# A change to a kernel

A Trainium2 kernel in raw Bass. Each change is traced through the code before it is run; then its result is given, and at the end why.

## The inputs

From the reference program:

~~~python
D_MODEL = 1024
BATCH = 1
SEQ = 512
DEPTH = 1
HEAD_DIM = 64
NSA_HEADS = D_MODEL // (2 * HEAD_DIM)
NSA_KV_GROUPS = max(1, NSA_HEADS // 4)
NSA_HPG = NSA_HEADS // NSA_KV_GROUPS
NSA_CMP_LEN = 32
NSA_CMP_STRIDE = 16
NSA_CMP_HID = 128
NSA_SEL_BLOCK = 64
NSA_SEL_TOP = 16
NSA_WINDOW = 512
NSA_Q_CHUNK = 64
MOBA_HEADS = D_MODEL // (2 * HEAD_DIM)
MOBA_BLOCK = 256
MOBA_TOP = 3
MOBA_Q_CHUNK = 32
N_EXPERTS = 32
TOP_K = 4
D_FF = 1024
SWIGLU_LIMIT = 7.0
SWIGLU_ALPHA = 1.702
MOE_BLOCK = 128
EPS = 1e-6
NEG = -1e30
FORCE_SCORE = 1e4
NSA_W = NSA_HEADS * HEAD_DIM
NSA_KV_W = NSA_KV_GROUPS * HEAD_DIM
MOBA_W = MOBA_HEADS * HEAD_DIM
MIX_W = NSA_W + MOBA_W
IN_WIDTHS = (NSA_W, NSA_KV_W, NSA_KV_W, NSA_KV_W, NSA_KV_W, NSA_KV_W, NSA_KV_W,
             3 * NSA_HEADS, MOBA_W, MOBA_W, MOBA_W)
IN_W = sum(IN_WIDTHS)
_gather_blocks = jax.vmap(jax.vmap(lambda blocks, idx: blocks[idx]))
MIX_WIDTH = D_MODEL
DA_HEADS = 4
DA_QK_DIM = 64
DA_V_DIM = 2 * DA_QK_DIM
def setup_inputs(seed=0):
    out = dict(first_inputs(seed))
    for name, value in second_inputs(seed + 1).items():
        if name != "x":
            out[name + "_2"] = value
    return out
def setup_inputs(seed=0):
    import zlib
    import numpy as np
    out = dict(_drawn_inputs(seed))
    spreads = {}
    factors = {'ada_b': 3.011,
     'ln1_g': 8.0,
     'ln2_g': 4.075,
     'nsa_q_gain': 8.0,
     'nsa_k_gain': 8.0,
     'nsa_cmp_pos': 3.671,
     'moba_q_gain': 8.0,
     'moba_k_gain': 8.0,
     'router_b': 4.09,
     'exp_b1': 8.0,
     'exp_b2': 8.0,
     'norm_w_2': 3.894,
     'q_norm_w_2': 8.0,
     'k_norm_w_2': 8.0,
     'lambda_q1_2': 8.0,
     'lambda_k1_2': 8.0,
     'lambda_q2_2': 5.86,
     'lambda_k2_2': 4.655,
     'subln_w_2': 8.0}
    for name, (base, spread) in spreads.items():
        noise = np.random.default_rng([zlib.crc32(name.encode()), seed]).standard_normal(out[name].shape)
        drawn = base * np.exp(spread * noise) if base else spread * noise
        out[name] = jnp.asarray(drawn.astype(out[name].dtype))
    for name, factor in factors.items():
        out[name] = (out[name] * factor).astype(out[name].dtype)
    return out
~~~

## The kernel

This version passes the check below. Parts that the changes do not touch are left out, as marked.

~~~python
from contextlib import ExitStack
import concourse.bass as bass
from concourse import mybir
F32 = mybir.dt.float32
I32 = mybir.dt.int32
U32 = mybir.dt.uint32
ALU = mybir.AluOpType
ACT = mybir.ActivationFunctionType
X = mybir.AxisListType.X
P = 128
S = 512
D = 1024
NT = S // P
ND = D // P
EPS = 1e-6
NEG = 1e30
HD = 64
# ... lines 18 to 23 left out
SLOTS = 12
SW = 256
FIRST_SLOT = 7
GENERAL_AT = 19
EMPTY = 16 * S
# ... lines 29 to 41 left out
    at, before = FIRST_SLOT, {}
    for name, part, n in plan:
        before[name, part] = at
# ... lines 45 to 47 left out
    after = [("w_in_2", i, 1) for i in (4, 5, 0, 1, 2, 3, *range(6, 14))] + [("w_out_2", i, 1) for i in range(4)]
    at = moe + SLOTS * NEXP
    for name, part, n in after:
        before[name, part] = at
# ... lines 52 to 62 left out
def two_block_layer(nc, x, vec_rows_in, misc_in, ada_w, w_in, nsa_cmp_pos, nsa_cmp_w1, nsa_cmp_w2, w_out, router_w,
# ... lines 64 to 70 left out
    h2_dram = nc.dram_tensor("h2_rows", (S, D), F32, kind="Internal").ap()
    y_dram = nc.dram_tensor("expert_sums", (S, D), F32, kind="Internal").ap()
    with ExitStack() as ctx:
        def sb(name, shape, dt=F32):
            return ctx.enter_context(nc.sbuf_tensor(name, shape, dt))
        def sem(name):
            return ctx.enter_context(nc.semaphore(name))
        bank = [ctx.enter_context(nc.psum_tensor(f"bank{i}", [P, 512], F32)) for i in range(8)]
        ring = sb("ring", [P, SLOTS, 8, SW])
        ringf = ring[:, :, :, :].rearrange("p s k c -> p (s k c)")
        resT = sb("resT", [P, ND, S])
        hT = sb("hT", [P, ND, S])
# ... lines 83 to 104 left out
        qkT = room(0, [8, S])
        vtok = room(4096, [NT, S])
        gtok = room(6144, [NT, S])
        OM = 8192
        omix = room(OM, [NT, D])
        x_rows = omix
        rows_out = omix
        BI = OM + 4096
        bias8 = room(BI, [HEADS, S])
        bias4 = room(BI, [4, 896])
        decay = room(BI, [4, 896])
        WK = BI + 4096
        work = room(WK, [4, S])
        biased = [work[:, 0, :], work[:, 1, :]]
        probT = [work[:, 2, :], work[:, 3, :]]
        p_nsa = qkT[:, 6, :]
        moba_p = [work[:, n, :] for n in range(4)] + [omix[:, n, 0:S] for n in range(4)]
        pair_pT = [omix[:, :, 512:1024], room(6144, [NT, S])]
        sq = [work[:, 0, :], work[:, 1, :]]
        rr = [work[:, 2, :], work[:, 3, :]]
# ... lines 125 to 127 left out
        cmp_pT = room(WK + 1024, [2, S])
        vc_diag = qkT[:, 6, :].rearrange("p (g c) -> p g c", g=2)
        ada_sum = (2 * [room(6144 + SW * n, [SW]) for n in range(8)] +
                   [omix[:, n // 2, 512 + SW * (n % 2):512 + SW * (n % 2 + 1)] for n in range(8)])
# ... lines 132 to 140 left out
        gate_part = room(OM + 3072, [S])
        kv_turned = [room(OM, [S]), room(OM + 512, [S])]
# ... lines 143 to 151 left out
        h_raw = room(OM, [ND, S])
        y_last, hot_last = u_in[:, 0, :], room(7168, [S])
        over_xg = hT[:, 0:2, :].rearrange("p a n -> p (a n)")
        over_xgT = hT[:, 2:4, :].rearrange("p a n -> p (a n)").rearrange("p (k q) -> p k q", q=CAP)
        over_onehot = hT[:, 4, :].rearrange("p (i q) -> p i q", q=CAP)
        over_meta = hT[:, 5, 0:4]
        over_actT = room(OM, [4, 8, QUAD])
        posmT = room(OM + 1024, [S], NEXP)
# ... lines 160 to 167 left out
        gatesT = room(7168, [S], NEXP)
        lgT = room(7168, [S])
        y_rows = [room(at, [D]) for at in (0, D, 2 * D, BI)]
        rw, rw_s, rw_p = (room(OM + 3072 + SW * n, [ND, NEXP]) for n in range(3))
        rw_sum, shift_lg = room(OM + 3840, [NEXP]), room(OM + 3872, [NEXP])
        sq4 = [work[:, n, :] for n in range(4)]
        sq_part = work[:, 0, :]
        b2_keep = room(OM, [D], NEXP)
        h2_rows = room(BI, [NT, D])
# ... lines 177 to 183 stand in the diff
        meta, part_of = room(WK + 256, [8]), room(WK + 272, [2, 4])
        *meta_r, over_meta_r = [room(WK + 1024 + 16 * n, [4, 4]) for n in range(5)]
        *dst_r, over_dst = [sb(f"dst_r{n}", [P, 2], U32) for n in range(5)]
        dst_f = sb("dst_f", [P, 4])
        repl = room(WK, [P])
        slot_row, slot_base = room(WK + 288, [3]), room(WK + 296, [3])
        empty_row, half_of = small[:, 48:49], small[:, 49:50]
        quad = sb("quad", [P, 1])
        tie_row, tie_col = sb("tie_row", [NEXP, NEXP]), sb("tie_col", [NEXP, 1])
# ... lines 193 to 204 left out
        mn = sb("mn", [P, 4])
        ls = sb("ls", [P, 4])
        cf = sb("cf", [P, 4])
        cs = sb("cs", [P, 4, 32])
        MISC = 4 * HD + P + 8 + NEXP
        misc = sb("misc", [P, MISC])
        lam_rows = misc[:, 0:4 * HD].rearrange("p (a b) -> p a b", b=HD)
        subln = misc[:, 4 * HD:4 * HD + P]
        ret_decays = misc[:, 4 * HD + P:4 * HD + P + 8]
# ... lines 214 to 219 stand in the diff
        junk = small[:, junk_c:junk_c + 1]
        row_ok = small[:, valid_c:valid_c + NT]
        a1, a2 = small[:, a1_c:a1_c + 8], small[:, a2_c:a2_c + 8]
        gain = small[:, g_c:g_c + 6]
        lam = small[:, lam_c:lam_c + 6]
        o_cell = small[:, o_c:o_c + 4]
        eps = small[:, eps_c:eps_c + 1]
        col32 = small[:, 62:63]
        da_over = small[:, 44:48]
# ... lines 229 to 254 left out
        mixT_t, mixT_ok, out_t, res_ok = sem("mixT_t"), sem("mixT_ok"), sem("out_t"), sem("res_ok")
# ... lines 256 to 270 left out
        places_in, repl_ok, perm_ok, turned_ok, order_ok = (
            sem(n) for n in ("places_in", "repl_ok", "perm_ok", "turned_ok", "order_ok"))
        waited_sp, waited_pe, waited_dve, waited_pool = (sem("waited_" + n) for n in ("sp", "pe", "dve", "pool"))
        exp_ok, over_in = sem("exp_ok"), sem("over_in")
        y_in = [sem(f"y_in{i}") for i in range(NT)]
        y_zero, turned = sem("y_zero"), sem("turned")
        y_used = sem("y_used")
        b2_t, b2_ok = sem("b2_t"), sem("b2_ok")
        hot_last_ok, y_last_ok = sem("hot_last_ok"), sem("y_last_ok")
        f_t, f_ok, f_out = sem("f_t"), sem("f_ok"), sem("f_out")
        g_dv, g_ac = sem("g_dv"), sem("g_ac")
        rt_s, rt_d, rt_o, rt_f = sem("rt_s"), sem("rt_d"), sem("rt_o"), sem("rt_f")
        rt_pv, rt_rd, rt_m = sem("rt_pv"), sem("rt_rd"), sem("rt_m")
        lgT_ok, lg_ok, sel_ok, gT_ok = sem("lgT_ok"), sem("lg_ok"), sem("sel_ok"), sem("gT_ok")
        CMP_BANK = (3, 4, 7, 5)
        C_LAID, C_CUBE, C_HID, C_SQ, C_KN, C_VD, C_KT, C_S, C_P, C_O = 1, 2, 3, 4, 5, 6, 7, 8, 10, 15
        def slot(n):
            return n % SLOTS
        def fill_of(n):
            return (n - slot(n)) // SLOTS + (0 if slot(n) < FIRST_SLOT else 1)
        def arrived(eng, name, part=0, slots=1):
            n = PLACE[name, part]
            for m in range(n, n + slots):
                eng.wait_ge(landed[slot(m)], 16 * fill_of(m))
        def chunk(name, part=0):
            return ring[:, slot(PLACE[name, part]), :, :]
# ... lines 297 to 302 left out
        nsa_jobs = [t_job("kv_cmp", 0, 0, qkT[:, 6, :]), t_job("kv_cmp", 0, P, qkT[:, 7, :])]
        nsa_jobs += [t_job("q_nsa", t // 2, P * (t % 2), qkT[:, t, :], 0) for t in range(4)]
        nsa_jobs += [dict(kind="G", how="sigmoid", dst=nsa_gate[:, :, :], name=None, g=None, scale=None)]
        nsa_jobs += [t_job("kv_slc", 0, 0, qkT[:, 4, :], 1),
                     v_job("kv_slc", 0, P, P, 0, vtok[:, :, 0:P])]
        nsa_jobs += [t_job("kv_win", 0, 0, qkT[:, 5, :], 1),
                     v_job("kv_win", 0, P, P, 0, vtok[:, :, P:2 * P])]
        moba_jobs = [t_job("q_moba", t // 2, P * (t % 2), qkT[:, t, :], 2) for t in range(4)]
        moba_jobs += [t_job("k_moba", t // 2, P * (t % 2), qkT[:, 4 + t, :], 3) for t in range(4)]
# ... lines 312 to 315 left out
        da_jobs = [t_job("w_in_2", t // 2, P * (t % 2), qkT[:, t, :], 4) for t in range(4)]
        da_jobs += [t_job("w_in_2", 2 + t // 2, P * (t % 2), qkT[:, 4 + t, :], 5) for t in range(4)]
        da_jobs = da_values + da_jobs
        da_jobs += [v_job("w_in_2", 6 + c, 0, SW, 2 * i, gtok[:, 2 * i:2 * i + 2, SW * c:SW * c + SW], "silu")
                    for c in range(2) for i in range(2)]
        ret_jobs = [t_job("w_in_2", 8, P * t, qkT[:, t, :], scale=HD ** -0.5) for t in range(2)]
        ret_jobs += [t_job("w_in_2", 9, P * t, qkT[:, 2 + t, :]) for t in range(2)]
        ret_jobs += [v_job("w_in_2", 10 + c, 0, SW, 2 * i, vtok[:, 2 * i:2 * i + 2, SW * c:SW * c + SW])
                     for c in range(2) for i in range(2)]
        ret_jobs += [v_job("w_in_2", 12 + c, 0, SW, 2 * i, gtok[:, 2 * i:2 * i + 2, SW * c:SW * c + SW], "silu")
# ... lines 326 to 337 left out
        def pe_project(pe, jobs, h0=None, after={}, half={}):
# ... lines 339 to 352 left out
            for j in jobs:
# ... lines 354 to 360 left out
                if j["kind"] == "T":
                    for k in range(ND):
# ... lines 363 to 365 left out
                        mm = pe.matmul(z[:, :], w, hT[:, k, :], start=(k == 0), stop=(k == ND - 1))
# ... lines 367 to 370 left out
                elif j["kind"] == "V":
                    wd = j["width"]
                    x = h_raw if j["how"] == "root" else hT
                    if j is da_values[0]:
                        pe.wait_ge(hs_ok, 3 * ND)
                    for n in range(S // wd):
# ... lines 377 to 383 left out
                        if n == 0 and j["at"] in half:
                            half[j["at"]]()
                else:
                    pe.wait_ge(gate_in, 17)
                    for k in range(ND):
                        c = k % 4
                        mm = pe.matmul(z[32 * c:32 * (c + 1), :], gate_all[:, 24 * k:24 * k + 32], hT[:, k, :],
# ... lines 391 to 445 left out
        def act_project(act, link, jobs, after={}):
            for j in jobs:
# ... lines 448 to 455 left out
                if j["how"] == "norm":
                    if j["norm_at"] >= 2:
                        act.wait_ge(z_free, n_done_before(ALL_JOBS, j["norm_at"] - 2))
                    act.activation(sq[j["norm_at"] % 2], z_bank(j)[:, :], ACT.Square).then_inc(z_sq, 1)
                    act.wait_ge(z_mean, j["norm_at"] + 1)
                    link(act.activation(job_r(j), mean_bank(j)[:, :], ACT.Ln, bias=eps))
                    act.activation(job_r(j), job_r(j), ACT.Exp, scale=-0.5).then_inc(z_r, 1)
# ... lines 463 to 466 left out
        def dve_project(dve, link, jobs, after={}):
            for j in jobs:
# ... lines 469 to 474 left out
                elif j["how"] == "root":
                    dve.wait_ge(z_done, j["at"] + 1)
                    root = row_root[:, j["i0"]:j["i0"] + 2].unsqueeze(2).to_broadcast([P, 2, SW])
# ... lines 478 to 493 left out
        for br in range(2):
            for i, h in [(i, h) for t in range(4) for i in range(NT) for h in (t, t + 4)]:
                    half = HD * (h // 4)
                    nsa_steps.append(dict(
                        q=qkT[half:half + HD, h % 4, i * P:(i + 1) * P], k=qkT[half:half + HD, 4 + br, 0:P * (i + 1)],
                        v=lambda kt, br=br: vtok[:, kt, P * br:P * br + P], vw=HD, v0=half,
                        bias=bias8[:, h, S - P * (i + 1):S], blocks=i + 1,
                        over=nsa_gate[:, i, 3 * h + br + 1:3 * h + br + 2], dst=omix[:, i, HD * h:HD * h + HD], add=True))
        for i, h in [(i, h) for t in range(4) for i in range(NT) for h in (2 * t, 2 * t + 1)]:
                half = HD * (h % 2)
                moba_steps.append(dict(
                    q=qkT[half:half + HD, h // 2, i * P:(i + 1) * P], k=qkT[half:half + HD, 4 + h // 2, 0:P * (i + 1)],
                    v=lambda kt, h=h: vtok[:, kt, P * (h // 2):P * (h // 2) + P], vw=HD, v0=half,
                    bias=bias8[:, h, S - P * (i + 1):S], blocks=i + 1,
                    i=i, half=h % 2))
        for h in range(4):
            for i in range(NT):
                da_steps.append(dict(
                    q=[qkT[HD * m:HD * m + HD, h, i * P:(i + 1) * P] for m in range(2)],
                    k=[qkT[HD * m:HD * m + HD, 4 + h, :] for m in range(2)],
                    v=lambda kt, h=h: vtok[:, kt, P * h:P * h + P],
                    bias=bias4[:, h, 384 - P * i:384 - P * i + S], dst=omix[:, i, P * h:P * h + P]))
# ... lines 516 to 559 left out
        def act_attend(act, steps):
# ... lines 561 to 567 left out
            for m, st in enumerate(steps):
# ... lines 569 to 574 left out
                act.activation(st["p"][:, 0:w], st["p"][:, 0:w], ACT.Exp, scale=-1.0,
                               bias=mn[:, n % 4:n % 4 + 1], accum_out=ls[:, n % 4:n % 4 + 1]).then_inc(s_exp, 1)
# ... lines 577 to 599 left out
        def dve_attend(dve, link, steps, beside=False):
# ... lines 601 to 616 left out
            for m in range(len(steps) + 3):
                if m < len(steps):
# ... lines 619 to 623 left out
                    dve.tensor_tensor_reduce(out=st["p"][:, 0:w], in0=bank[n % 3][:, 0:w], in1=st["bias"],
                                             scale=1.0, scalar=3e38, op0=ALU.add, op1=ALU.min,
                                             accum_out=mn[:, n % 4:n % 4 + 1]).then_inc(s_bias, 1)
# ... lines 627 to 632 left out
        def mixed_turned(pe, t):
            if t >= 2:
                pe.wait_ge(mixT_ok, t - 1)
            for i in range(NT):
                mm = pe.transpose(bank[6 + t % 2][:, i * P:(i + 1) * P], omix[:, i, t * P:(t + 1) * P], ident[:, :])
            mm.then_inc(mixT_t, 1)
        def pe_moba(pe):
# ... lines 640 to 651 left out
            def values(t):
# ... lines 653 to 655 left out
                for b in range(NT):
                    for h in range(2):
                        lanes = slice(HD * h, HD * (h + 1))
                        mm = pe.matmul(bank[6 + t % 2][lanes, P * b:S], vtok[:, b, P * t + HD * h:P * t + HD * (h + 1)],
                                       pair_pT[h][:, b, P * b:S], start=(b == 0), stop=(b == NT - 1), skip_group_check=True)
# ... lines 661 to 674 left out
        def act_moba(act):
            def mixed(t):
                act.wait_ge(mixT_t, t + 1)
                act.activation(hT[:, t, :], bank[6 + t % 2][:, :], ACT.Copy).then_inc(mixT_ok, 1)
            def copy(st):
# ... lines 680 to 683 left out
                act.activation(pair_pT[st["half"]][:, 0:i + 1, P * i:P * (i + 1)],
                               bank[4 + n % 2][:, 0:P * (i + 1)].rearrange("p (b q) -> p b q", q=P), ACT.Copy).then_inc(t_ok, 1)
            for m, st in enumerate(moba_steps):
# ... lines 687 to 693 left out
                act.activation(st["p"][:, 0:w], st["p"][:, 0:w], ACT.Exp, scale=-1.0,
                               bias=mn[:, n % 4:n % 4 + 1], accum_out=ls[:, n % 4:n % 4 + 1]).then_inc(s_exp, 1)
# ... lines 696 to 699 left out
        def dve_moba(dve, link):
# ... lines 701 to 706 left out
            def take(t):
                dve.wait_ge(o_done, O_NSA + PAIR * (t + 1))
                dve.tensor_copy(hT[:, 4 + t, :], bank[6 + t % 2][:, :]).then_inc(o_acc, PAIR)
            for m in range(len(moba_steps) + 2):
                if m < len(moba_steps):
# ... lines 712 to 720 left out
                    dve.tensor_tensor_reduce(out=st["p"][:, 0:w], in0=bank[n % 4][:, 0:w], in1=st["bias"],
                                             scale=1.0, scalar=3e38, op0=ALU.add, op1=ALU.min,
                                             accum_out=mn[:, n % 4:n % 4 + 1]).then_inc(s_bias, 1)
# ... lines 724 to 760 left out
        def da_exps(act, j):
            for m in range(2):
# ... lines 763 to 766 left out
                act.activation(da_p[j % 3][m], da_p[j % 3][m], ACT.Exp, scale=-1.0,
                               bias=mn[:, n % 4:n % 4 + 1], accum_out=ls[:, n % 4:n % 4 + 1]).then_inc(s_exp, 1)
# ... lines 769 to 779 left out
        def da_minima(dve, j):
            if j >= 3:
                dve.wait_ge(t_done, O_MOBA + j - 2)
            for m in range(2):
                n = O_MOBA + 2 * j + m
                dve.wait_ge(s_done, n + 1)
                dve.tensor_tensor_reduce(out=da_p[j % 3][m], in0=bank[DA_BANK[n % 4]][:, :], in1=da_steps[j]["bias"],
                                         scale=1.0, scalar=3e38, op0=ALU.add, op1=ALU.min,
                                         accum_out=mn[:, n % 4:n % 4 + 1]).then_inc(s_bias, 1)
# ... lines 789 to 811 left out
        def act_norm(act, link, r):
            for t in range(ND):
# ... lines 814 to 817 left out
                act.activation(sq[t % 2], resT[:, t, :], ACT.Square).then_inc(sq_ok, 1)
            act.wait_ge(sum_ok, ND * (r + 1))
            link(act.activation(rr[0], bank[0][:, :], ACT.Ln, scale=1.0 / D, bias=eps))
            act.activation(rr[0], rr[0], ACT.Exp, scale=-0.5).then_inc(rstd_ok, 1)
# ... lines 822 to 824 left out
                pe.matmul(bank[0][:, :], ones[:, :], sq[t % 2], start=(t == 0), stop=(t == ND - 1)).then_inc(sum_ok, 1)
        def dve_norm(dve, link, r, scale, done):
            dve.wait_ge(rstd_ok, r + 1)
            refine_root_of(dve, link, rr[0], bank[0][:, :], 1.0 / D, sq[0])
            for t in range(ND):
                dve.scalar_tensor_tensor(out=hT[:, t, :], in0=resT[:, t, :], scalar=scale[:, t:t + 1], in1=rr[0],
                                         op0=ALU.mult, op1=ALU.mult).then_inc(done, 1)
        def act_shift(act, r, shift):
            for t in range(ND):
# ... lines 834 to 846 stand in the diff
                        route_part(pe, range(4) if n < ND - 1 else range(4, ND - 1))
                mm.then_inc(out_t, 1)
                if r == 1 and n >= 2:
                    result_rows(pe, n - 2)
        def route_part(pe, tiles):
            for t in tiles:
                c = t % 4
                pe.wait_ge(sq_ok, ND + t + 1)
                pe.matmul(bank[0][QUAD * c:QUAD * (c + 1), :], ones[:, 0:QUAD], sq4[c], start=(t < 4), stop=(t >= 3))\
                  .then_inc(sum_ok, 1)
            pe.wait_ge(rw_ok, 2)
            for t in tiles:
                c = t % 4
                mm = pe.matmul(bank[6][NEXP * c:NEXP * (c + 1), :], rw_s[:, t, :], resT[:, t, :], start=(t < 4), stop=(t >= 3))
# ... lines 861 to 870 stand in the diff
        def result_rows(pe, t):
            pe.wait_ge(res_ok, 2 * ND + t + 1)
            if t >= 2:
                pe.wait_ge(f_ok, t - 1)
            for i in range(NT):
                mm = pe.transpose(bank[5 + t % 2][:, P * i:P * i + P], resT[:, t, i * P:(i + 1) * P], ident[:, :])
            mm.then_inc(f_t, 1)
        def act_mixed(act, t):
            act.wait_ge(mixT_t, 4 + t + 1)
            act.activation(hT[:, t, :], bank[TURNED_BANK[t]][:, :], ACT.Copy).then_inc(mixT_ok, 1)
        def dve_out(dve, r, scale, res0, after={}):
# ... lines 882 to 896 left out
        def _(sp):
            def rows(ap):
                return ap.rearrange("(k p) n -> p k n", p=P)
            def load(name, part, n, m):
# ... lines 901 to 912 left out
                dst = ring[:, slot(n), :, :]
# ... lines 914 to 939 left out
            def first_rows(e, k, signal):
                sp.dma_start(ring[:, k, :, :].rearrange("p a b -> p (a b)"),
                             w1_rows[:, k, bass.ds(e, 1), :].rearrange("p e n -> p (e n)")).then_inc(signal, 16)
            def second_rows(e, q, signal):
                sp.dma_start(ring[:, 8 + q, :, :].rearrange("p a b -> p (a b)"),
# ... lines 945 to 997 left out
        def _(pool):
            count = [0]
            def link(ins):
                count[0] += 1
                ins.then_inc(pool_c, 1)
                pool.wait_ge(pool_c, count[0])
# ... lines 1004 to 1011 left out
            for c in range(4):
                rows = slice(32 * c, 32 * (c + 1))
# ... lines 1014 to 1024 left out
            pool.memset(eps, EPS).then_inc(consts, 1)
            pool.memset(col32, 32.0).then_inc(consts, 1)
            pool.iota(work[:, 0, :], pattern=[[-1, S]], base=S - P, channel_multiplier=1,
                      allow_small_or_imprecise_dtypes=True).then_inc(dist_ok, 1)
            for h in range(HEADS):
                pool.wait_ge(scaled_ok, h + 1)
                pool.affine_select(out=bias8[:, h, :], in_=bias8[:, h, :], compare_op=ALU.is_ge, fill=NEG,
                                   base=S - P, pattern=[[-1, S]], channel_multiplier=1).then_inc(bias_ok, 1)
# ... lines 1033 to 1035 left out
            for kv in range(2):
                pool.wait_ge(z_free, kv + 1)
                for g in range(2):
                    pool.dma_start(kv_turned[kv][HD * (1 - g):HD * (2 - g), :], qkT[HD * g:HD * (g + 1), 6 + kv, :])\
# ... lines 1040 to 1071 left out
            def fetch(sg, n, quads):
# ... lines 1073 to 1075 left out
                pool.indirect_dma_start(sg.rows_in[0:rows, :], None, h2_dram,
                                        bass.IndirectOffsetOnAxis(sg.source[0:rows, 0:1], 0),
                                        bounds_check=S - 1, oob_is_err=False)\
# ... lines 1079 to 1084 left out
            def put(sg, n, parts, puts, dst, quads):
                pool.wait_ge(sg.dst, n)
                pool.wait_ge(sg.y_ok, parts + PARTS[quads])
                if quads == 4:
                    put_rows(sg, y_dram, S - 1, dst[:, 0:1], ybuf)
                else:
                    put_rows(sg, y_halves, 2 * S - 1, dst[:, 0:1], ybuf[:, 0:2 * SW])
                if quads == 3:
                    put_rows(sg, y_quarters, 4 * S - 1, dst[:, 1:2], ybuf[:, 2 * SW:3 * SW])
# ... lines 1094 to 1124 left out
        def _(act):
            count = [0]
            def link(ins):
                count[0] += 1
                ins.then_inc(ac, 1)
                act.wait_ge(ac, count[0])
# ... lines 1131 to 1138 left out
            act.activation(vecs[:, 88:96], vecs[:, 72:80], ACT.Exp, scale=-1.0).then_inc(silu_e, 1)
# ... lines 1140 to 1145 left out
            link(act.activation(row_root, row_sum, ACT.Ln, scale=1.0 / D, bias=eps))
            act.activation(row_root, row_root, ACT.Exp, scale=-0.5).then_inc(rstd_ok, 1)
            act.wait_ge(mod_ok, 1)
            act_shift(act, 0, mod[:, 0:8])
            def gelu_exp():
                act.wait_ge(c_dv, C_CUBE)
                act.activation(hid_t[:, :, :], hid_t[:, :, :], ACT.Exp, scale=-2.0 * 0.7978845608028654).then_inc(c_ac, 1)
            def key_roots():
                act.preload_act_table_set("natural_log_exp_and_others")
                act.wait_ge(c_dv, C_SQ)
                link(act.activation(cs[0:CMP_N, 0, 0:2], cs[0:CMP_N, 1, 0:2], ACT.Ln, bias=eps[0:CMP_N, :], scale=1.0 / HD))
                act.activation(cs[0:CMP_N, 0, 0:2], cs[0:CMP_N, 0, 0:2], ACT.Exp, scale=-0.5).then_inc(c_ac, 1)
            def cmp_exp():
                for g in range(2):
                    act.wait_ge(c_dv, C_S + g)
                    act.activation(cmp_s[:, 16 * g:16 * g + 16, :], cmp_s[:, 16 * g:16 * g + 16, :], ACT.Exp, scale=-1.0)\
# ... lines 1162 to 1169 left out
            act.wait_ge(mixT_ok, 4)
# ... lines 1171 to 1173 left out
            for t in range(ND):
# ... lines 1175 to 1180 left out
                act.activation(sq4[t % 4], resT[:, t, :], ACT.Square).then_inc(sq_ok, 1)
            act.wait_ge(sum_ok, 2 * ND)
            link(act.activation(row_root, bank[1][:, 0:NT], ACT.Ln, scale=1.0 / (32 * D), bias=eps))
            act.activation(row_root, row_root, ACT.Exp, scale=-0.5).then_inc(rstd_ok, 1)
            act.wait_ge(hs_ok, 2 * ND)
            for i in range(NT):
# ... lines 1187 to 1193 left out
                if i == 1:
                    act.wait_ge(lg_ok, 1)
                    for j in range(NT):
                        act.activation(gates[:, j, :], lg[:, j, :], ACT.Exp, bias=m8[:, j, 7:8]).then_inc(r_ac, 1)
            act.wait_ge(r_pe, 5)
            act.activation(posmT, bank[3][0:NEXP, :], ACT.Copy).then_inc(turned_ok, 1)
            def rows_in(sg, n, to, quads):
                rows = QUAD * quads
                for a in range(2):
                    act.wait_ge(sg.xt, n + (a + 1))
                    for k in range(4):
                        t = 4 * a + k
                        ins = act.activation(to[:, t, 0:rows], bank[6 + a][:, rows * k:rows * (k + 1)], ACT.Identity,
                                             scale=a2[:, t:t + 1], bias=mod[:, 24 + t:25 + t])
# ... lines 1208 to 1249 left out
            for t in range(ND):
                if t >= 4:
                    act.wait_ge(sum_ok, 2 * ND + t - 3)
                act.activation(sq4[t % 4], resT[:, t, :], ACT.Square).then_inc(sq_ok, 1)
            act.wait_ge(g_dv, 1)
            act.activation(lam[:, 2:4], lam[:, 0:2], ACT.Exp).then_inc(g_ac, 1)
            link(act.activation(lgam[:, 2, :], lgam[:, 1, :], ACT.Exp, scale=-1.0))
            act.activation(lgam[:, 4, :], lgam[:, 2, :], ACT.Ln, bias=ones[:, 0:1]).then_inc(g_ac, 1)
# ... lines 1258 to 1260 left out
            link(act.activation(row_root, bank[6][:, 0:NT], ACT.Ln, scale=1.0 / (32 * D), bias=eps))
            act.activation(row_root, row_root, ACT.Exp, scale=-0.5).then_inc(rstd_ok, 1)
# ... lines 1263 to 1268 left out
            act_da(act)
            def inverse_roots(n):
                act.wait_ge(rt_f, n + 1)
                link(act.activation(ms[:, :], ms[:, :], ACT.Ln, scale=1.0 / P, bias=eps))
                act.activation(ms[:, :], ms[:, :], ACT.Exp, scale=-0.5).then_inc(rt_o, 1)
            for i in range(NT):
                inverse_roots(i)
            for h in range(4):
                act.wait_ge(g_dv, 2 + h)
# ... lines 1278 to 1292 stand in the diff
                    act.activation(rows_out[:, :, P * t:P * (t + 1)], bank[5 + t % 2][:, :].rearrange("p (i d) -> p i d", i=NT),
                                   ACT.Copy).then_inc(f_ok, 1)
                act.wait_ge(f_ok, t1)
                act.dma_start(out[0].rearrange("(i p) d -> p i d", p=P)[:, :, P * t0:P * t1],
                              rows_out[:, :, P * t0:P * t1]).then_inc(f_out, 16)
            act.wait_ge(f_out, 16 * len(OUT_PARTS))
        @block.tensor
        def _(pe):
            pe.wait_ge(vec_in, 2 * 16)
# ... lines 1302 to 1373 left out
            def cmp_scores():
                pe.wait_ge(c_dv, C_KT)
                for n in range(4 * NT):
                    for g in range(2):
                        i, hh = n // 4, n % 4
                        mm = pe.matmul(bank[5 + g][:, CMP_N * n:CMP_N * (n + 1)],
                                       qkT[HD * g:HD * g + HD, hh, i * P:(i + 1) * P], kcT[HD * g:HD * g + HD, :],
# ... lines 1381 to 1465 left out
            def first_layer(sg, rowsT, quads, wait_slot, used, between=lambda k: None):
                for k in range(ND):
                    wait_slot(k)
                    w = ring[:, k, :, :].rearrange("p a b -> p (a b)").rearrange("p (h n) -> p h n", h=2)
# ... lines 1470 to 1482 left out
            def second_layer(sg, rowsT, quads, wait_slot, used):
                for q in range(4):
                    wait_slot(8 + q)
                    for j in range(2):
                        w = ring[:, 8 + q, 4 * j:4 * j + 4, :].rearrange("p a b -> p (a b)")
# ... lines 1488 to 1578 left out
            for t in range(4):
                for h in range(2):
                    rows = slice(HD * h, HD * (h + 1))
# ... lines 1582 to 1608 left out
                for j in range(2):
                    da_scores(pe, da_steps[j])
            v0, v1 = da_values[0]["at"], da_values[1]["at"]
            pe_project(pe, da_jobs, ND, {v0: square_sums, v1: roots_in_rows, da_jobs[-2]["at"]: first_scores},
                       {v1: token_sums})
            pe.wait_ge(z_free, da_jobs[-1]["at"] + 1)
            pe_da(pe)
            pe.wait_ge(o_acc, O_DA)
            pe_project(pe, ret_jobs)
            pe.wait_ge(z_free, ret_jobs[0]["at"] + 1)
# ... lines 1619 to 1650 stand in the diff
        @block.vector
        def _(dve):
            count = [0]
            def link(ins):
                count[0] += 1
                ins.then_inc(dv, 1)
                dve.wait_ge(dv, count[0])
            def bc(ap, shape):
                return ap.to_broadcast(shape)
            dve.wait_ge(vec_t, 1)
# ... lines 1661 to 1671 left out
            for h in range(HEADS):
                dve.tensor_scalar(bias8[:, h, :], work[:, 0, :], 2.0 ** -(h + 1), None, ALU.mult).then_inc(scaled_ok, 1)
# ... lines 1674 to 1682 left out
            for i in range(NT):
                squares = hT[:, 2 * i:2 * i + 2, :].rearrange("p a n -> p (a n)")
                dve.tensor_tensor_reduce(out=squares, in0=x_rows[:, i, :], in1=x_rows[:, i, :], scale=1.0, scalar=0.0,
                                         op0=ALU.mult, op1=ALU.add, accum_out=row_sum[:, i:i + 1]).then_inc(sq_ok, ND // NT)
# ... lines 1687 to 1698 left out
            for t in range(ND):
                dve.scalar_tensor_tensor(out=hT[:, t, :], in0=resT[:, t, :], scalar=a1[:, t:t + 1], in1=bank[3][:, :],
# ... lines 1701 to 1705 left out
            def lay_out():
                dve.wait_ge(turned, 4 * 16)
                for kv in range(2):
                    for r in range(2):
                        for g in range(2):
                            lanes = slice(HD * r, HD * (r + 1))
                            z = (qkT[lanes, 6 + kv, :] if r == g else kv_turned[kv][lanes, :])\
# ... lines 1713 to 1738 left out
            def keys_values():
# ... lines 1740 to 1743 left out
                dve.tensor_reduce(cs[0:CMP_N, 1, 0:2], kc_n[:, :].rearrange("p (g d) -> p g d", g=2), X, ALU.add).then_inc(c_dv, 1)
                dve.wait_ge(c_ac, 2)
                r2, m2, t2 = (cs[0:CMP_N, a, 0:2] for a in (0, 1, 2))
                link(dve.tensor_scalar(m2, m2, 1.0 / HD, EPS, ALU.mult, ALU.add))
                refine_root(dve, link, r2, m2, t2)
                for g in range(2):
                    ins = dve.tensor_scalar(kc_n[:, HD * g:HD * g + HD], kc[:, HD * g:HD * g + HD], cs[0:CMP_N, 0, g:g + 1],
# ... lines 1751 to 1765 left out
            def cmp_softmax():
                for g in range(2):
                    part = slice(16 * g, 16 * g + 16)
# ... lines 1769 to 1772 left out
                    link(dve.tensor_reduce(cs[:, 1, part], cmp_s[:, part, :], X, ALU.min))
                    dve.tensor_tensor(cmp_s[:, part, :], cmp_s[:, part, :], bc(cs[:, 1, part].unsqueeze(2), [P, 16, CMP_N]),
                                      ALU.subtract).then_inc(c_dv, 1)
                for g in range(2):
                    part = slice(16 * g, 16 * g + 16)
                    dve.wait_ge(c_ac, 3 + g)
                    link(dve.tensor_reduce(cs[:, 2, part], cmp_s[:, part, :], X, ALU.add))
                    link(dve.reciprocal(cs[:, 2, part], cs[:, 2, part]))
                    c4 = cs[:, 3, part].rearrange("p (i h) -> p i h", i=NT)
                    link(dve.tensor_tensor(c4, nsa_gate[:, :, 12 * g:12 * g + 12:3],
                                           cs[:, 2, part].rearrange("p (i h) -> p i h", i=NT), ALU.mult))
                    link(dve.tensor_scalar(c4[:, 0, :], c4[:, 0, :], row_ok[:, 0:1], None, ALU.mult))
                    dve.tensor_tensor(cmp_s[:, part, :], cmp_s[:, part, :], bc(cs[:, 3, part].unsqueeze(2), [P, 16, CMP_N]),
                                      ALU.mult).then_inc(c_dv, 1)
            dve_project(dve, link, nsa_jobs, {2: lay_out, 4: gelu, 6: keys_values, 8: cmp_softmax})
            for i in range(NT):
                dve.wait_ge(c_pe, 8 + i)
                dve.tensor_copy(omix[:, i, 0:512], bank[CMP_BANK[i]][:, :]).then_inc(c_dv, 1)
# ... lines 1791 to 1803 left out
            def router_weights():
                dve.wait_ge(rt_in, 32)
                dve.tensor_tensor(rw_s, rw, bc(a2.unsqueeze(2), [P, ND, NEXP]), ALU.mult).then_inc(rw_ok, 1)
                link(dve.tensor_tensor(rw_p, rw, bc(mod[:, 24:32].unsqueeze(2), [P, ND, NEXP]), ALU.mult))
                dve.tensor_reduce(rw_sum, rw_p.rearrange("p k n -> p n k"), X, ALU.add).then_inc(rw_ok, 1)
# ... lines 1809 to 1823 left out
            link(dve.tensor_tensor(lg, bank[7][:, 0:NT * NEXP].rearrange("p (i e) -> p i e", e=NEXP),
                                   bc(row_root.unsqueeze(2), [P, NT, NEXP]), ALU.mult))
            link(dve.tensor_tensor(lg, lg, bc(shift_lg.unsqueeze(1), [P, NT, NEXP]), ALU.add))
# ... lines 1827 to 1830 left out
            thr = bc(m8[:, :, TOPK - 1:TOPK], [P, NT, NEXP])
# ... lines 1832 to 1834 left out
            link(dve.tensor_reduce(m8[:, :, 6:7], sel, X, ALU.add))
# ... lines 1836 to 1839 left out
            link(dve.tensor_tensor(posm, posm, bc(m8[:, :, 6:7], [P, NT, NEXP]), ALU.is_le))
# ... lines 1841 to 1845 left out
            link(dve.tensor_reduce(m8[:, :, 5:6], gates, X, ALU.add))
            link(dve.reciprocal(m8[:, :, 5:6], m8[:, :, 5:6]))
            dve.tensor_tensor(gates, gates, bc(m8[:, :, 5:6], [P, NT, NEXP]), ALU.mult).then_inc(sel_ok, 1)
            dve.wait_ge(sel_ok, 2)
            tb = bc(tok_id.unsqueeze(2), [P, NT, NEXP])
            dve.tensor_scalar(route[:, :, :, 0], tb, -float(S), None, ALU.add)
# ... lines 1852 to 1869 left out
            def who(sg, base, at, rows):
                dve.tensor_tensor(sg.lookup[:, :, 0:rows], bc(base.unsqueeze(1), [P, NT, rows]), bc(at, [P, NT, rows]),
# ... lines 1872 to 1875 left out
            def sources(sg, n, rows):
# ... lines 1877 to 1879 left out
                dve.tensor_scalar(sg.source[0:rows, :], bank[4][0:rows, 0:1], float(S), None, ALU.add).then_inc(sg.src, 1)
                if rows == 3 * QUAD:
                    ins = dve.tensor_tensor(sg.place[0:rows, :].rearrange("p (g c) -> p g c", g=2),
                                            bc(bank[4][0:rows, 0:4].unsqueeze(1), [rows, 2, 4]), part_of[0:rows, :, :],
# ... lines 1884 to 1887 left out
            def targets(sg, n, to, dst, quads):
                dve.wait_ge(sg.rows, n)
                at = slice(2, 3) if quads == 4 else slice(0, 2 if quads == 3 else 1)
# ... lines 1891 to 1896 left out
            def biases(sg, e):
                settle(sg, dve.tensor_copy(b1_one.unsqueeze(2), b1T[:, :, bass.ds(e, 1)]))
                settle(sg, dve.transpose(b1_rows.rearrange("p (k q) -> p k q", q=QUAD),
                                         bc(b1_one.unsqueeze(2), [P, 16, QUAD])))
# ... lines 1901 to 1928 left out
            link(dve.tensor_reduce(rank_col[:, :], key_row[:, :], X, ALU.add))
# ... lines 1930 to 1941 left out
            dve.tensor_copy(repl[0:HD, :].rearrange("p (h t) -> p h t", h=2),
                            bc(ident[0:HD, 0:HD].unsqueeze(1), [HD, 2, HD]))
            link(dve.tensor_copy(repl[HD:HD + QUAD, :].rearrange("p (h t) -> p h t", h=4),
                                 bc(ident[HD:HD + QUAD, HD:HD + QUAD].unsqueeze(1), [QUAD, 4, QUAD])))
# ... lines 1946 to 1969 left out
            def general_path():
                extra = dve.value_load(extra_i[0:1, 0:1], min_val=0, max_val=31)
                with dve.If(extra > 0):
                    with dve.Fori(0, extra) as o:
# ... lines 1974 to 1977 left out
                        dve.tensor_reduce(o_cell[:, 1:2], cnt[:, 3, :], X, ALU.add)
                        dve.tensor_tensor(cnt[:, 3, :], cnt[:, 3, :], cnt[:, 1, :], ALU.mult)
                        dve.drain()
                        dve.tensor_reduce(o_cell[:, 2:3], cnt[:, 3, :], X, ALU.add)
# ... lines 1982 to 1990 left out
                        dve.tensor_reduce(o_cell[:, 2:3], cnt[:, 0, :], X, ALU.add)
                        dve.tensor_reduce(order_c[:, :], cnt[:, 3, :], X, ALU.add)
# ... lines 1993 to 2051 left out
            for m in range(2):
                dve.tensor_tensor_reduce(out=lam_rows[:, 2 * m, :], in0=lam_rows[:, 2 * m, :], in1=lam_rows[:, 2 * m + 1, :],
                                         scale=1.0, scalar=0.0, op0=ALU.mult, op1=ALU.add, accum_out=lam[:, m:m + 1])
# ... lines 2055 to 2058 left out
            dve.wait_ge(g_ac, 2)
# ... lines 2060 to 2084 left out
            def normed():
                dve.wait_ge(sum_ok, 3 * ND + 2)
                for t in range(ND):
                    dve.scalar_tensor_tensor(out=hT[:, t, :], in0=resT[:, t, :], scalar=vecs[:, 64 + t:65 + t],
# ... lines 2089 to 2095 left out
            for i in range(NT):
                o4 = omix[:, i, 0:512].rearrange("p (h d) -> p h d", h=4)
                t4 = work[:, 0, :].rearrange("p (h d) -> p h d", h=4)
                link(dve.tensor_tensor(t4, o4, o4, ALU.mult))
                dve.tensor_reduce(ms[:, :], t4, X, ALU.add).then_inc(rt_f, 1)
                dve.wait_ge(rt_o, i + 1)
                link(dve.tensor_tensor(o4, o4, bc(ms[:, :].unsqueeze(2), [P, 4, P]), ALU.mult))
                link(dve.tensor_tensor(o4, o4, bc(subln.unsqueeze(1), [P, 4, P]), ALU.mult))
                link(dve.tensor_tensor(omix[:, i, 0:512], omix[:, i, 0:512], gtok[:, i, :], ALU.mult))
            def exponents():
                dve.wait_ge(dist_ok, 4)
                for h in range(4):
                    d2 = decay[:, h, :].rearrange("p (a b) -> p a b", a=2)
                    dve.tensor_scalar(d2, ret_dist, 0.0, lgam[:, 7, h:h + 1], ALU.max, ALU.mult)
                    link(dve.tensor_scalar(ret_tmp, ret_dist, 0.0, lgam[:, 7, 4 + h:5 + h], ALU.min, ALU.mult))
# ... lines 2111 to 2141 stand in the diff
def packed(inputs):
    import numpy as _np
    rows = [_np.asarray(inputs[n]).reshape(-1, P) for n in ("ada_b", "ln1_g", "ln2_g", "norm_w_2", "c")]
    for n in ("nsa_q_gain", "nsa_k_gain", "moba_q_gain", "moba_k_gain", "q_norm_w_2", "k_norm_w_2"):
        gain = _np.asarray(inputs[n])
        rows.append(_np.concatenate([gain, gain], axis=1))
    flat = [_np.asarray(inputs[n]) for n in ("lambda_q1_2", "lambda_k1_2", "lambda_q2_2", "lambda_k2_2", "subln_w_2",
                                             "ret_decay_fwd_2", "ret_decay_bwd_2", "router_b")]
    return {**inputs, "vec_rows": _np.concatenate(rows, axis=0), "misc": _np.concatenate(flat, axis=1)}
def kernel(**inputs):
# ... lines 2152 to 2161 left out
    args.append(nc.dram_tensor("out_0_dram", (1, S, D), F32, kind="ExternalOutput").ap())
# ... lines 2163 to 2165 left out
~~~

## The check

Each version is built for the chip and then run in the instruction-level simulator with its race detector on. The run must end, and the outputs must be finite and agree with the reference within bounds. A version can fail by a data race, a semaphore race, a deadlock, NaN or inf, wrong values, a read of memory that it has not written, or a refusal by the build. The simulator fills memory that was never written with NaN and refuses most reads of bytes that still belong to an earlier tile.

## Change 1, to the kernel above

~~~diff
--- before.py
+++ after.py
@@ -177,7 +177,8 @@
         vec_rows = room(WK + 512, [P], 86)
         pos_rows = room(WK + 1024, [2 * P], CMP_L // 2)
         da_p = [[biased[0], biased[1]], *([omix[:, a, 512:1024], omix[:, a + 1, 512:1024]] for a in (0, 2))]
-        ret_s = [work, qkT[:, 4:8, :]]
+        ret_s = [ring[:, 6 + h, :, :].rearrange("p a b -> p (a b)").rearrange("p (k q) -> p k q", q=S) for h in range(4)]
+        ret_squares = work[:, 0, 0:P]
         ret_dist = omix[:, 2:4, 512:960]
         ret_tmp = omix[:, 0:2, 512:960]
         m8 = sb("m8", [P, NT, 8])
@@ -214,6 +215,7 @@
         rb_row = misc[:, 4 * HD + P + 8:MISC]
         lgam = cs[:, 0:2, :].rearrange("p a (b c) -> p (a b) c", c=8)
         ms = small[:, 44:48]
+        ret_ms = [cs[:, 2, 8 * h:8 * h + NT] for h in range(4)]
         eps_c, tok_c, junk_c, valid_c = 0, 1, 5, 6
         a1_c, g_c, a2_c, lam_c, o_c = 10, 18, 24, 32, 40
         tok_id = small[:, tok_c:tok_c + NT]
@@ -834,13 +836,18 @@
                 act.wait_ge(hs_ok, ND * r + t + 1)
                 act.activation(hT[:, t, :], hT[:, t, :], ACT.Identity, bias=shift[:, t:t + 1]).then_inc(h_ok, 1)
         def pe_out(pe, r, name, res0):
-            pe.wait_ge(mixT_ok, 4 + ND * r)
+            if r == 0:
+                pe.wait_ge(mixT_ok, 4)
             for n in range(ND):
                 if n % 2 == 0:
                     arrived(pe, name, n // 2)
                 if n >= 3:
                     pe.wait_ge(res_ok, res0 + n - 2)
                 for k in range(ND):
+                    if r == 1 and n == 0:
+                        if k == ND - 2:
+                            turn_mixed(pe, ND - 1)
+                        pe.wait_ge(mixT_ok, 4 + k + 1)
                     mm = pe.matmul(bank[2 + n % 3][:, :], chunk(name, n // 2)[:, k, P * (n % 2):P * (n % 2) + P],
                                    hT[:, k, :], start=(k == 0), stop=(k == ND - 1))
                     if r == 0 and k == ND // 2 and n in (ND - 3, ND - 1):
@@ -861,10 +868,14 @@
             if t == 3:
                 mm = pe.matmul(bank[1][:, P:P + NEXP], ones[:, :], rw_sum, start=True, stop=True)
             mm.then_inc(r_pe, 1)
-        TURNED_BANK = (5, 6, 0, 1, 2, 3, 0, 1)
+        TURNED_BANK = (6, 7, 6, 7, 0, 1, 5, 0)
         def turn_mixed(pe, t):
-            if t >= 6:
-                pe.wait_ge(mixT_ok, 4 + t - 3)
+            if t in (2, 3):
+                pe.wait_ge(mixT_ok, 4 + t - 1)
+            if t >= 4:
+                pe.wait_ge(rt_m, t - 3)
+            if t == ND - 1:
+                pe.wait_ge(mixT_ok, 4 + 5)
             for i in range(NT):
                 mm = pe.transpose(bank[TURNED_BANK[t]][:, i * P:(i + 1) * P], omix[:, i, t * P:(t + 1) * P], ident[:, :])
             mm.then_inc(mixT_t, 1)
@@ -1278,15 +1289,24 @@
                 act.activation(decay[:, h, :], decay[:, h, :], ACT.Exp).then_inc(g_ac, 1)
             act_project(act, link, ret_jobs)
             act.preload_act_table_set("natural_log_exp_and_others")
-            for t in range(2):
+            def ret_roots(h):
+                for i in range(NT):
+                    act.wait_ge(rt_pv, NT * h + i + 1)
+                    act.activation(ret_squares, bank[6 + h % 2][:, i * P:(i + 1) * P], ACT.Square,
+                                   accum_out=ret_ms[h][:, i:i + 1]).then_inc(rt_f, 1)
+                act.wait_ge(rt_f, NT * (h + 2))
+                link(act.activation(ret_ms[h], ret_ms[h], ACT.Ln, scale=1.0 / P, bias=eps))
+                act.activation(ret_ms[h], ret_ms[h], ACT.Exp, scale=-0.5).then_inc(rt_o, 1)
+            for t in range(4):
                 act_mixed(act, t)
-            for h in range(4):
-                if h == 3:
-                    for t in (2, 3):
-                        act_mixed(act, t)
-                inverse_roots(NT + h)
-            for t in range(4, ND):
-                act_mixed(act, t)
+            ret_roots(0)
+            ret_roots(1)
+            act_mixed(act, 4)
+            ret_roots(2)
+            act_mixed(act, 5)
+            ret_roots(3)
+            act_mixed(act, 6)
+            act_mixed(act, 7)
             for n, (t0, t1) in enumerate(OUT_PARTS):
                 for t in range(t0, t1):
                     act.wait_ge(f_t, t + 1)
@@ -1619,32 +1639,38 @@
             for t in range(2):
                 turn_mixed(pe, t)
             pe.wait_ge(z_free, ret_jobs[-1]["at"] + 1)
+            def ret_scores(n):
+                pair, kt = n // NT, n % NT
+                if n >= 3:
+                    pe.wait_ge(rt_d, 2 * (n - 2))
+                for hh in range(2):
+                    half = slice(HD * hh, HD * (hh + 1))
+                    pe.matmul(bank[2 * (n % 3) + hh][:, :], qkT[half, 2 + pair, kt * P:(kt + 1) * P], qkT[half, pair, :],
+                              start=True, stop=True).then_inc(rt_s, 1)
             def ret_values(h):
+                pe.wait_ge(rt_d, 8 * (h // 2) + 7 + h % 2)
+                if h < 2:
+                    pe.wait_ge(mixT_ok, 4 + 3 + h)
+                else:
+                    pe.wait_ge(rt_m, h - 1)
                 for i in range(NT):
-                    if h == 0 and i in (1, 2):
-                        pe.wait_ge(mixT_ok, 4 + i)
                     for kt in range(NT):
-                        if i == 0:
-                            pe.wait_ge(rt_d, 4 * h + kt + 1)
-                        if kt == 0 and h >= 1:
-                            pe.wait_ge(rt_rd, 4 * (h - 1) + i + 1)
-                        mm = pe.matmul(bank[4 + i][:, 0:P], ret_s[h % 2][:, kt, i * P:(i + 1) * P],
+                        mm = pe.matmul(bank[6 + h % 2][:, i * P:(i + 1) * P], ret_s[h][:, kt, i * P:(i + 1) * P],
                                        vtok[:, kt, P * h:P * (h + 1)], start=(kt == 0), stop=(kt == NT - 1))
                     mm.then_inc(rt_pv, 1)
-            for h in range(4):
-                half = HD * (h % 2)
-                for kt in range(NT):
-                    if h >= 1:
-                        pe.wait_ge(rt_d, 4 * (h - 1) + kt + 1)
-                    pe.matmul(bank[kt][:, :], qkT[half:half + HD, 2 + h // 2, kt * P:(kt + 1) * P],
-                              qkT[half:half + HD, h // 2, :], start=True, stop=True).then_inc(rt_s, 1)
-                if h >= 1:
-                    ret_values(h - 1)
+            for n in range(6):
+                ret_scores(n)
+            turn_mixed(pe, 2)
+            turn_mixed(pe, 3)
+            ret_scores(6)
+            ret_values(0)
+            ret_scores(7)
+            ret_values(1)
+            turn_mixed(pe, 4)
+            ret_values(2)
+            turn_mixed(pe, 5)
             ret_values(3)
-            for t in range(2, ND):
-                if t >= 4:
-                    pe.wait_ge(rt_m, t - 3)
-                turn_mixed(pe, t)
+            turn_mixed(pe, 6)
             pe_out(pe, 1, "w_out_2", 2 * ND)
             for t in (ND - 2, ND - 1):
                 result_rows(pe, t)
@@ -2111,31 +2137,25 @@
                     dve.tensor_tensor(d2, d2, ret_tmp, ALU.subtract).then_inc(g_dv, 1)
                     dve.wait_ge(g_dv, 2 + h)
             dve_project(dve, link, ret_jobs, {ret_jobs[3]["at"]: exponents})
-            def decayed(h):
-                dve.wait_ge(g_ac, 3 + h)
-                for kt in range(NT):
-                    dve.wait_ge(rt_s, 4 * h + kt + 1)
-                    if h >= 2:
-                        dve.wait_ge(rt_pv, 4 * (h - 1))
-                    dve.tensor_tensor(ret_s[h % 2][:, kt, :], bank[kt][:, :],
+            def decayed(n):
+                pair, kt = n // NT, n % NT
+                dve.wait_ge(g_ac, 4 + 2 * pair)
+                for hh in range(2):
+                    h = 2 * pair + hh
+                    dve.wait_ge(rt_s, 2 * n + hh + 1)
+                    dve.tensor_tensor(ret_s[h][:, kt, :], bank[2 * (n % 3) + hh][:, :],
                                       decay[:, h, 384 - P * kt:384 - P * kt + S], ALU.mult).then_inc(rt_d, 1)
             def ret_norm(h):
-                oh = omix[:, :, 512 + P * h:512 + P * (h + 1)]
+                dve.wait_ge(rt_o, NT + h + 1)
                 for i in range(NT):
-                    dve.wait_ge(rt_pv, 4 * h + i + 1)
-                    dve.tensor_copy(oh[:, i, :], bank[4 + i][:, 0:P]).then_inc(rt_rd, 1)
-                dve.wait_ge(rt_rd, 4 * (h + 1))
-                t4 = hT[:, ND - 1, :].rearrange("p (i d) -> p i d", i=NT)
-                link(dve.tensor_tensor(t4, oh, oh, ALU.mult))
-                dve.tensor_reduce(ms[:, :], t4, X, ALU.add).then_inc(rt_f, 1)
-                dve.wait_ge(rt_o, NT + h + 1)
-                link(dve.tensor_tensor(oh, oh, bc(ms[:, :].unsqueeze(2), [P, NT, P]), ALU.mult))
-                dve.tensor_tensor(oh, oh, gtok[:, :, P * h:P * (h + 1)], ALU.mult).then_inc(rt_m, 1)
-            for h in range(5):
-                if h < 4:
-                    decayed(h)
-                if h >= 1:
-                    ret_norm(h - 1)
+                    ins = dve.scalar_tensor_tensor(out=omix[:, i, 512 + P * h:512 + P * (h + 1)],
+                                                   in0=bank[6 + h % 2][:, i * P:(i + 1) * P], scalar=ret_ms[h][:, i:i + 1],
+                                                   in1=gtok[:, i, P * h:P * (h + 1)], op0=ALU.mult, op1=ALU.mult)
+                ins.then_inc(rt_m, 1)
+            for n in range(2 * NT):
+                decayed(n)
+            for h in range(4):
+                ret_norm(h)
             dve_out(dve, 1, None, 2 * ND)
 _INS = ["x", "vec_rows", "misc", "ada_w", "w_in", "nsa_cmp_pos", "nsa_cmp_w1", "nsa_cmp_w2", "w_out", "router_w",
         "exp_w1", "exp_b1", "exp_w2", "exp_b2", "w_in_2", "w_out_2"]
~~~

### Trace

1. Hunks in the diff's order.
 - `ret_s` moves to ring slots 6 to 9. `ret_squares` is `work[:, 0, 0:P]`.
 - `ret_ms` is four [P, 4] pieces of `cs[:, 2, :]`.
 - `pe_out` waits on `mixT_ok` per k for r == 1 and issues `turn_mixed(7)` inside n == 0.
 - `TURNED_BANK` becomes (6, 7, 6, 7, 0, 1, 5, 0), with new waits.
 - ACT gets `ret_roots`, with `rt_f` and `rt_o`, among the `act_mixed` calls.
 - PE gets `ret_scores` on banks 0 to 5 and `ret_values` on banks 6 and 7.
 - DVE gets `decayed(n)` over head pairs and a `ret_norm` that reads PSUM; `rt_rd` and the `oh` copies go.

2. Ring slots. Does `ret_s` overwrite weights still needed? One slot holds 8 * 256 = 2048 floats, which is [4, 512]. The expert code uses fixed slots 0 to 11, and `at = moe + SLOTS * NEXP` keeps the residue, so the `after` list puts w_in_2 parts 4, 5, 0, 1, 2, 3 in slots 0 to 5, parts 6 to 11 in slots 6 to 11, parts 12 and 13 in 0 and 1, and w_out_2 in 2 to 5. (The start value of `moe` is in a left-out line; the fixed slots imply residue 0.) Slots 6 to 9 hold parts 6 to 9, read last by DA gate jobs and the first four ret jobs. DVE writes only after `rt_s`, raised by PE matmuls behind those reads. The Trainium skill's TensorE page states that matmuls complete in program order. The plan lists no later fill of slots 6 to 9. This closes.

3. Small buffers. `lgam` is `cs[:, 0:2, :]`; `ret_ms` occupies columns 0-3, 8-11, 16-19 and 24-27 of `cs[:, 2, :]`, so they are disjoint. `ret_squares` overlies `work[:, 0]`, last read in the printed DVE code by the DA norm before `rt_f`, which ACT awaited in `inverse_roots(3)`. Any scratch use in ret jobs is behind `z_free`, then PE, then `rt_pv`. ACT's repeated overwrites of `ret_squares` run on one strict FIFO and nobody reads them.

4. Score rotation. n = 0 uses banks 0, 1; n = 2 uses 4, 5; n = 3 returns to 0, 1 and waits `rt_d >= 2`, both halves of `decayed(0)`. n = 7 uses banks 2, 3 and waits 10, `decayed(4)`, the last user. `decayed(n)` waits `rt_s` 2n+1 and 2n+2, matching PE order. `g_ac` 4 covers the exponentials of heads 0 and 1 (2 + 2), and 6 those of heads 2 and 3.

5. Value inputs. Head 0's four writes are `rt_d` 1, 3, 5, 7; the wait is 7. Head 1: 8. Head 2: 15. Head 3: 16. Each covers every kt. Banks: head 0 awaits `mixT_ok` 7, the copy of tile 2 out of bank 6; head 1 awaits 8, tile 3 out of bank 7; head 2 awaits `rt_m` 1; head 3 awaits `rt_m` 2. Reuse between heads is closed.

6. Turning. Tiles 0 and 1 now go to banks 6 and 7 before the wait for the last ret job; `z_bank` is defined in left-out lines, so whether bank 7 serves projections is not decidable here. Tiles 2 and 3 wait `mixT_ok` 5 and 6. Tile 4 waits `rt_m` 1 and takes bank 0, last read by `decayed(6)`, which DVE ran before `ret_norm(0)`. Tile 5 takes bank 1 with `rt_m` 2, tile 6 bank 5 with `rt_m` 3. Tile 7 takes bank 0 again with `rt_m` 4 and `mixT_ok` 9, the copy of tile 4.

7. Could the chain deadlock? PE: scores 0 to 5, turns 2 and 3, score 6, values 0, score 7, values 1, turn 4, values 2, turn 5, values 3, turn 6, output. DVE needs score 7 before `ret_norm(0)`; score 7 needs only `rt_d` 10. ACT does mixed 0 to 3, roots 0 and 1, mixed 4, roots 2, mixed 5, roots 3, mixed 6 and 7. At n = 0 the output matmuls wait `mixT_ok` 5 to 10 for k = 0 to 5, all available; at k = 6 tile 7 is turned before waits 11 and 12. No cycle exists. The transposes write bank 0 while the open group is in bank 2, so accumulation survives.

8. Roots. `rt_f` stands at 4 after the DA norm; ACT adds four per head, giving 8, 12, 16, 20 = `NT * (h + 2)`. `rt_o` is 4, then 5 to 8, matching `NT + h + 1`. Ln is linked before Exp. The `ret_norm` operand set has one PSUM tensor, one SBUF tensor and a [P, 1] scalar, which is legal. The result is the same normalised, gated product as before.

9. Who touches banks 6 and 7 at once? PE for head 0 runs i = 0, writes bank 6 columns 0 to 127, raises `rt_pv` to 1 and goes straight to i = 1 at columns 128 to 255. ACT waits only `rt_pv >= NT * h + i + 1` = 1, then activates from `bank[6 + h % 2][:, i * P:(i + 1) * P]`. The columns are disjoint and the sum read is complete, so values would be right by bytes. No line holds the matmuls of i = 1 until that read ends.

10. Does bank sharing matter? The Trainium skill's PSUM page says a TensorE write and a ScalarE read in one bank and quadrant at once raise a collision, disjoint columns included. All 128 partitions are used by both. The replaced code placed each i in `bank[4 + i]`, so its DVE copy of i = 0 did not share a bank with the matmul of i = 1. By the time of values 0, ACT has little left beyond the copy of tile 3, because PE first waits for `rt_d` 8 at score 6. ACT is therefore likely ready at `rt_pv` 1, and overlap follows. The same occurs for heads 1 to 3. Later `start=True` clears only bits, so the finished columns keep their data.

11. Weighing. Slots, counts, reuse and ordering all close in bytes. The remaining exposure is the bank-level overlap of PE and ACT on banks 6 and 7. The forecast is a bank conflict, with real doubt over whether the detector judges banks or only bytes.

Verdict before the run: it fails with a data race (chance of passing: 47 in 100).

### Result

The version failed with a data race.

~~~text
PsumBankConflict: PSUM bank conflict (core 0): Activation READ(bank6) and the earlier PE WRITE(bank6) both use PSUM bank 6, partitions 0-31, and nothing orders them: the earlier instruction is PE instruction #6738 and engine Activation is only synchronized with PE instructions through #6728.
Prior Instruction I-13856 :  PE Matmult out=[dt.float32@bank6_set+384:[[512, 128], [1, 128]]] in=[dt.float32@arena_set+4608:[[18432, 128], [1, 128]], dt.float32@ring_set+13184:[[24576, 128], [1, 128]]] start_tensor_calc=False stop_tensor_calc=False tile_size=(128, 128) tile_position=(0, 0) 
Current Instruction I-5332 : ACT Activation wait:S[rt_pv]>=1 out=[dt.float32@arena_set+16384:[[18432, 128], [1, 128]], dt.float32@cs_set+64:[[128, 128], [1, 1]]] in=[dt.float32@bank6_set:[[512, 128], [1, 128]], 0, 1, 0] func=ActivationFunctionType.Square  update:S[rt_f]++1
~~~

## Trying a fix

Steps 9 and 10 found it. `rt_pv` >= 1 is PE #6728; #6738, ten matmuls on, is i = 3, kt = 1 at `bank6` column 384. ACT must await the head's last sum, `NT * (h + 1)`; that keeps two banks for values, and one line covers every head.

~~~diff
--- before.py
+++ after.py
@@ -1292,5 +1292,5 @@
             def ret_roots(h):
                 for i in range(NT):
-                    act.wait_ge(rt_pv, NT * h + i + 1)
+                    act.wait_ge(rt_pv, NT * (h + 1))
                     act.activation(ret_squares, bank[6 + h % 2][:, i * P:(i + 1) * P], ACT.Square,
                                    accum_out=ret_ms[h][:, i:i + 1]).then_inc(rt_f, 1)
~~~

All sixteen matmuls of a head now precede ACT's first read of its bank, and the next write there waits on `rt_m`, behind ACT's roots and DVE's reads. Counts 4, 8, 12 and 16 need nothing from that same head's roots, so no cycle appears. The unlinked overwrites of `ret_squares` and the later banks of tiles 4 to 7 were not reached by the failed run; they are the remaining doubt. Chance of passing: 84 in 100.

The patched version failed with a data race.

~~~text
RaceCondition: Single-core race (core 0)
WRITE(arena) without proper synchronization with prior op WRITE(arena) which is Activation instruction #762, but this WRITE is only synchronized with Activation instructions through #760.
Prior Instruction I-5332 : ACT Activation wait:S[rt_pv]>=4 out=[dt.float32@arena_set+16384:[[18432, 128], [1, 128]], dt.float32@cs_set+64:[[128, 128], [1, 1]]] in=[dt.float32@bank6_set:[[512, 128], [1, 128]], 0, 1, 0] func=ActivationFunctionType.Square  update:S[rt_f]++1
Current Instruction I-5334 : ACT Activation wait:S[rt_pv]>=4 out=[dt.float32@arena_set+16384:[[18432, 128], [1, 128]], dt.float32@cs_set+65:[[128, 128], [1, 1]]] in=[dt.float32@bank6_set+128:[[512, 128], [1, 128]], 0, 1, 0] func=ActivationFunctionType.Square  update:S[rt_f]++1
~~~

### A second try, on top of the first

The first fault is gone: the run passed the first read of `bank6` with `rt_pv` >= 4, and a race it hid now shows. The first patch needed nothing undone. Both instructions are Squares of `ret_roots(0)`. I-5332, for i = 0, writes `ret_squares` at arena 16384 and `cs` 64; I-5334, for i = 1, writes the same arena bytes and `cs` 65. The prior is Activation #762, while the later one is synchronized through #760 only. Step 3 of the trace took queue order for enough. The change set it off by giving every i one scratch [P, P] with no wait between. Each Square already raises `rt_f`, which stands at 4 after the DA norm, so before Square i of head h it must reach `NT * (h + 1) + i`. Waiting there needs no more scratch and covers every head.

~~~diff
--- before.py
+++ after.py
@@ -1293,4 +1293,5 @@
                 for i in range(NT):
                     act.wait_ge(rt_pv, NT * (h + 1))
+                    act.wait_ge(rt_f, NT * (h + 1) + i)
                     act.activation(ret_squares, bank[6 + h % 2][:, i * P:(i + 1) * P], ACT.Square,
                                    accum_out=ret_ms[h][:, i:i + 1]).then_inc(rt_f, 1)
~~~

Head 0 waits for 4, 5, 6, 7 and the last head for 16 to 19; each count comes from the DA norm and the Squares before it, so the waits end and order every overwrite of `ret_squares`. The `rt_f` wait before Ln keeps its count. DVE's products write separate columns of `omix`, and Exp follows a linked Ln. What remains is the unreached tail: tiles 4 to 7 and the output banks, whose printed waits close. Chance of passing: 87 in 100.

The patched version passed the check.

The run confirms both orders: values before Squares, and Square before Square. The patch cures the bank fault and orders the scratch overwrites; it was not run on a chip. It gives up overlap of a head's matmuls with its Squares, and of one Square with the next. Separate columns of `work` per `i` would be another place. For `i` = 0 the `rt_f` wait repeats one already met.

## Why change 1 failed

The deciding rule is on the Trainium skill's PSUM page: PE and Activation must be ordered by bank and quadrant, even on disjoint columns. The original kernel also signalled per `i`, but wrote `bank[4 + i][:, 0:P]`, so its DVE read and the next matmul were in different banks, and `rt_rd` guarded reuse by the next head.

The second rule is the detector's: two Activation writes to the same bytes need a completed wait or an explicit drain between them, and queue order alone is not taken for one. The scratch has no reader, so the added `rt_f` wait changes no value that the kernel uses: it serves the check, while the `rt_pv` wait is what removes the bank fault.

On a chip the failing version would be exposed to the bank fault: that page reports a collision error and mostly wrong data in the reader when such accesses overlap in time. Neither version was run on a chip.

The trace in hindsight. The forecast was right. Step 9 decided it, and step 10 supplied the bank rule; both hold. Step 11's doubt over "whether the detector judges banks or only bytes" is settled: it reported disjoint columns, 0 to 127 against 384 to 511. Step 10's "The same occurs for heads 1 to 3" follows from the missing order, but the message shows head 0 alone.

Step 3 fell short. It let the overwrites of `ret_squares` pass because they "run on one strict FIFO and nobody reads them", and the second run refused exactly that. Step 11's "Slots, counts, reuse and ordering all close in bytes" is therefore false by the detector's rule, and its "The remaining exposure is the bank-level overlap" left one fault out.

Step 2 rested on an assumed residue for `moe`, and step 6 left `z_bank` open because its definition is left out. The patched version changes neither the slots nor the turned banks, and it passed in the simulator.

To carry over. When results that had one PSUM bank each are packed into one bank, check that each read by another engine is ordered against every write to the same bank and quadrant: it either starts after the last write, or later writes wait until it ends. Disjoint columns do not separate two engines. To pass the detector, scratch rewritten by Activation also needs a completed wait or an explicit drain between its writes to the same bytes, even when nobody reads it.
